# A change to a kernel

A Trainium2 kernel in raw Bass. Each change is traced through the code before it is run; then its result is given, and at the end why.

## The inputs

From the reference program:

~~~python
D_MODEL = 1024
BATCH = 1
SEQ = 256
DEPTH = 1
HEAD_DIM = 64
MIX_WIDTH = D_MODEL
A_HEADS = (MIX_WIDTH // 2) // HEAD_DIM
A_KV_HEADS = 2
B_HEADS = (MIX_WIDTH - A_HEADS * HEAD_DIM) // HEAD_DIM
B_KV_HEADS = 2
A_W = A_HEADS * HEAD_DIM
A_KV_W = A_KV_HEADS * HEAD_DIM
B_W = B_HEADS * HEAD_DIM
B_KV_W = B_KV_HEADS * HEAD_DIM
IN_WIDTH = A_W + 2 * A_KV_W + B_W + 2 * B_KV_W
Q_BLOCK = 128
WINDOW = 128
GRID_W = 64
ROPE_THETA = 10000.0
REL_BUCKETS = 32
REL_MAX_DIST = 128
N_GROUPS = 4
EXPERTS_PER_GROUP = 8
TOP_K = 2
D_EXPERT = D_MODEL // 2
EPS = 1e-6
NEG_INF = -1e30
kernel_name = "hymba_axial_window_hmoe_encoder"
_drawn_inputs = setup_inputs
def setup_inputs(seed: int = 0) -> dict:
    key = jax.random.key(seed)
    ks = jax.random.split(key, 20)
    L, D, F = DEPTH, D_MODEL, D_EXPERT
    G, E = N_GROUPS, EXPERTS_PER_GROUP
    nrm = lambda k, shape, scale: jax.random.normal(k, shape, jnp.float32) * scale
    return {
        "x": nrm(ks[0], (BATCH, SEQ, D), 1.0),
        "norm1_g": 1.0 + nrm(ks[1], (L, D), 0.02),
        "w_in": nrm(ks[2], (L, D, IN_WIDTH), D ** -0.5),
        "qn_g": 1.0 + nrm(ks[3], (L, HEAD_DIM), 0.02),
        "kn_g": 1.0 + nrm(ks[4], (L, HEAD_DIM), 0.02),
        "sink": nrm(ks[5], (L, B_HEADS), 0.5),
        "rel_bias": nrm(ks[6], (REL_BUCKETS, B_HEADS), 0.5),
        "gnorm_a": 1.0 + nrm(ks[7], (L, A_W), 0.02),
        "gnorm_b": 1.0 + nrm(ks[8], (L, B_W), 0.02),
        "w_o": nrm(ks[9], (L, MIX_WIDTH, D), MIX_WIDTH ** -0.5),
        "norm2_g": 1.0 + nrm(ks[10], (L, D), 0.02),
        "w_group": nrm(ks[11], (L, D, G), D ** -0.5),
        "b_group": nrm(ks[12], (L, G), 0.01),
        "w_expert": nrm(ks[13], (L, D, G * E), D ** -0.5),
        "b_expert": nrm(ks[14], (L, G * E), 0.01),
        "w_gate": nrm(ks[15], (L, G, E, D, F), D ** -0.5),
        "w_up": nrm(ks[16], (L, G, E, D, F), D ** -0.5),
        "w_down": nrm(ks[17], (L, G, E, F, D), F ** -0.5),
        "final_g": 1.0 + nrm(ks[18], (D,), 0.02),
    }
def setup_inputs(seed=0):
    import zlib
    import numpy as np
    out = dict(_drawn_inputs(seed))
    spreads = {}
    factors = {'kn_g': 4.1,
     'sink': 8.0,
     'gnorm_a': 9.588,
     'gnorm_b': 10.763,
     'b_group': 26.473,
     'b_expert': 34.55,
     'final_g': 8.332,
     'norm2_g': 4.556}
    for name, (base, spread) in spreads.items():
        noise = np.random.default_rng([zlib.crc32(name.encode()), seed]).standard_normal(out[name].shape)
        drawn = base * np.exp(spread * noise) if base else spread * noise
        out[name] = __import__('jax').numpy.asarray(drawn.astype(out[name].dtype))
    for name, factor in factors.items():
        out[name] = (out[name] * factor).astype(out[name].dtype)
    return out
~~~

## The kernel

This version passes the check below. Parts that the changes do not touch are left out, as marked.

~~~python
from contextlib import ExitStack
import numpy as np
import concourse.bass as bass
from concourse import mybir
F32 = mybir.dt.float32
I32 = mybir.dt.int32
BF16 = mybir.dt.bfloat16
ALU = mybir.AluOpType
ACT = mybir.ActivationFunctionType
AX_X = mybir.AxisListType.X
P = 128
D = 1024
S = 256
TT = S // P
HD = 64
KC = D // P
IN_W = 1536
WINDOW = 128
BUCKETS = 32
GRID_W = 64
GROUPS, PER_GROUP = 4, 8
EXPERTS = GROUPS * PER_GROUP
F = D // 2
FC = F // P
EPS = 1e-6
NEG = -1e30
CAP = 64
HALF_CAP = CAP // 2
SLOT = 4096
RING = 11
PIECES = FC
FIXED = 4
SORTED_PAIRS = 2
PAIR_UNITS = FIXED // 2 + SORTED_PAIRS
QUAD_UNITS = (EXPERTS - 2 * PAIR_UNITS) // 4
UNITS = PAIR_UNITS + QUAD_UNITS
C_ID, C_UP, C_ONE, C_IOTA = 0, 128, 256, 384
C_ORD = C_IOTA + CAP
C_TIE = C_ORD + 8
C_TIE_COL = C_TIE + EXPERTS
C_E_COL = C_TIE_COL + 1
C_ALL = C_E_COL + 1
def shape_constants():
# ... lines 44 to 51 left out
    col = np.tile(np.arange(GRID_W), S // GRID_W).astype(np.float32)[:, None] * inv
    ang = np.concatenate([row, row, col, col], -1).reshape(TT, P, HD).transpose(1, 0, 2)
    sign = np.tile(np.repeat(np.array([-1.0, 1.0], np.float32), half // 2), 2)
# ... lines 55 to 69 left out
def bcast(ap, axis, n):
    v = ap.unsqueeze(axis)
    shape = list(v.shape)
    shape[axis] = n
    return v.broadcast_to(shape)
def fill_slot(f):
    return f % RING
def fill_count(f):
    return f // RING + 1
def ways(u):
    return 2 if u < PAIR_UNITS else 4
def first_expert(u):
    return 2 * u if u < PAIR_UNITS else 2 * PAIR_UNITS + 4 * (u - PAIR_UNITS)
def fill_at(u, m, a):
    return 3 * first_expert(u) + ways(u) * m + a
FILLED_BY = {fill_at(u, m, a): (u, m) for u in range(UNITS) for m in range(3) for a in range(ways(u))}
def build_encoder(nc, x, norm1_g, w_in, qn_g, kn_g, sink, rel_bias, gnorm_a, gnorm_b, w_o, norm2_g,
                  w_group, b_group, w_expert, b_expert, w_gate, w_up, w_down, final_g, consts, rope, onehot, out):
    bias_line = nc.dram_tensor("bias_line", [8, 4 * P], F32, kind="Internal").ap()
# ... lines 89 to 95 left out
    with ExitStack() as ctx:
        def sb(name, cols, dt=F32, parts=P):
            return ctx.enter_context(nc.sbuf_tensor(name, [parts, cols], dt))
        def sem(name):
            return ctx.enter_context(nc.semaphore(name))
# ... lines 101 to 103 left out
        region_q = sb("region_q", 2560)
        region_t = sb("region_t", 2560)
        region_v = sb("region_v", TT * 4 * 65)
        cst = sb("cst", C_ALL)
        g2b = sb("g2b", D)
        stat = sb("stat", 212)
        ident = cst[:, C_ID:C_ID + P]
        upper = cst[:, C_UP:C_UP + P]
        ones = cst[:, C_ONE:C_ONE + P]
        iota1 = cst[:, C_IOTA:C_IOTA + CAP]
        order8 = cst[:, C_ORD:C_ORD + 8]
        tie_row = cst[0:EXPERTS, C_TIE:C_TIE + EXPERTS]
        tie_col = cst[0:EXPERTS, C_TIE_COL:C_TIE_COL + 1]
# ... lines 117 to 148 left out
        pick = region_q[:, 1536:1792].rearrange("p (t s) -> p t s", t=TT)
# ... lines 150 to 152 left out
        hn = region_t[:, 0:2048].rearrange("p (t c k) -> p t c k", t=TT, c=KC)
# ... lines 154 to 164 left out
        router_b = sb("router_b", 36)
        sink_b = sb("sink_b", 8)
        rank1 = sb("rank1", TT * EXPERTS)[:].rearrange("p (t e) -> p t e", t=TT)
        weight = sb("weight", TT * EXPERTS)[:].rearrange("p (t e) -> p t e", t=TT)
# ... lines 169 to 184 left out
        ss2, rstd2 = stat[:, 200:202], stat[:, 202:204]
        ssf, rstdf = stat[:, 204:208], stat[:, 208:210]
        HALVES = [(t, slice(512 * half, 512 * half + 512)) for t in range(TT) for half in range(2)]
        at = [0]
        def scratch(n):
            at[0] += n
            return region_q[:, at[0] - n:at[0]]
        logits = scratch(TT * 36).rearrange("p (t n) -> p t n", t=TT)
        gmax, gsum, gw, top = scratch(TT), scratch(TT), scratch(TT), scratch(TT)
        m1, m2, e2, w1, w2 = (scratch(TT) for _ in range(5))
        g_off = scratch(TT * 4).rearrange("p (t n) -> p t n", t=TT)
        g_exp = scratch(TT * 4).rearrange("p (t n) -> p t n", t=TT)
        g_hot = scratch(TT * 4).rearrange("p (t n) -> p t n", t=TT)
        el_masked = scratch(TT * 32)
        el, first_e, hot1, hot2, w8, eq8 = (scratch(TT * 8).rearrange("p (t n) -> p t n", t=TT) for _ in range(6))
        chosen = scratch(TT * 32).rearrange("p (t e) -> p t e", t=TT)
        over_max = scratch(1)
        wide_e, wide_hot = scratch(1), scratch(EXPERTS)
        counts, cap_e, above_cap = scratch(EXPERTS), scratch(EXPERTS), scratch(EXPERTS)
        key_row, key_col, place = scratch(EXPERTS), scratch(1), scratch(1)
# ... lines 205 to 207 left out
        rank_s, weight_s = sorted_rw[:, 0], sorted_rw[:, 1]
        assert at[0] <= 1024
        ps = [ctx.enter_context(nc.psum_tensor(f"bank{b}", [P, 512], F32)) for b in range(8)]
        GATE, UP, GD0, GD1, TR, PW, SC0, SC1 = range(8)
# ... lines 212 to 224 left out
        sso_ready, ro_ready, mix_turned, mixT_ready, projected, h_added = map(sem, ("sso_ready", "ro_ready", "mix_turned", "mixT_ready", "projected", "h_added"))
        ss2_ready, rstd2_ready, hn_ready, h_turned, hTr_act, hTr_dve, routed, gexp_ready, e2_ready, router_ready = map(
            sem, ("ss2_ready", "rstd2_ready", "hn_ready", "h_turned", "hTr_act", "hTr_dve", "routed", "gexp_ready", "e2_ready", "router_ready"))
        gexp_asked, e2_asked, chosen_ready, ranked, flag_ready = map(sem, ("gexp_asked", "e2_asked", "chosen_ready", "ranked", "flag_ready"))
        k_squared, ssk_ready, hg_ready = map(sem, ("k_squared", "ssk_ready", "hg_ready"))
        dve_chain, pool_chain = sem("dve_chain"), sem("pool_chain")
        pick_ready, gathered, picks_turned, xg_act, xg_dve = map(sem, ("pick_ready", "gathered", "picks_turned", "xg_act", "xg_dve"))
        gate_done, up_done, silu_done, act_done, act_turned, hT_ready = map(sem, ("gate_done", "up_done", "silu_done", "act_done", "act_turned", "hT_ready"))
        down_done, y_ready, place_ready, scattered, sc_free = map(sem, ("down_done", "y_ready", "place_ready", "scattered", "sc_free"))
        ov_turned, ov_nT, ov_free, ov_in, ov_gu, ov_silu, ov_act, ov_act_turned, ov_hT, ov_y, ov_added = map(
# ... lines 235 to 239 left out
        KV, QB, QA = range(3)
        STEPS = [(g, jg, qt) for g in (1, 0) for qt in range(TT) for jg in range(2)]
        block = ctx.enter_context(nc.Block())
        @block.sync
        def _(sp):
            sp.dma_start(cst[:], consts).then_inc(consts_in, 16)
            for t, arrived in enumerate((x_in, x1_in)):
                sp.dma_start(h[:, t, :], x_t[t]).then_inc(arrived, 16)
# ... lines 248 to 259 left out
            def load(u, m, a, expert):
                f = fill_at(u, m, a)
                s = fill_slot(f)
                src = (gate_e, up_e, down_e)[m]
                sp.dma_start(slots[s], src[bass.ds(expert, 1)].rearrange("a p n -> (a p) n")).then_inc(slot_in[s], 16)
            def wait_used(f):
                u, m = FILLED_BY[f - RING]
                sp.wait_ge((gate_done, up_done, down_done)[m], (u + 1) * (2 if m == 2 else 1))
# ... lines 268 to 286 left out
            def order_of(u):
                e0 = first_expert(u)
                return [sp.value_load(expert_at[0:1, e0 + a:e0 + a + 1], min_val=0, max_val=EXPERTS - 1) for a in range(ways(u))]
# ... lines 290 to 332 left out
        def _(pool):
            n = [0]
            def link(ins):
                n[0] += 1
                ins.then_inc(pool_chain, 1)
                pool.wait_ge(pool_chain, n[0])
            def rstd(dst, src, width, cols, ready):
                link(pool.tensor_scalar(dst, src, 1.0 / width, EPS, ALU.mult, ALU.add))
                pool.tensor_tensor(dst, dst, neg_half[:, 0:cols], ALU.pow).then_inc(ready, 1)
# ... lines 342 to 377 left out
            link(pool.tensor_tensor(k2, k2, k_tmp, ALU.add))
            pool.tensor_tensor(k2, k2, bcast(rk, 3, HD), ALU.mult).then_inc(k_roped, 1)
            for t in range(TT):
                pool.wait_ge(qkv_cut, 5 + t)
# ... lines 382 to 389 left out
            pool.wait_ge(g2_in, 16)
            pool.wait_ge(scored, 8)
            for t in range(TT):
                pool.wait_ge(ss2_ready, t + 1)
                rstd(rstd2[:, t:t + 1], ss2[:, t:t + 1], D, 1, rstd2_ready)
                pool.tensor_tensor(hn[:, t].rearrange("p c k -> p k c"), h[:, t, :].rearrange("p (k c) -> p k c", c=KC),
                                   g2b[:].rearrange("p (k c) -> p k c", c=KC), ALU.mult).then_inc(hg_ready, 1)
            for t in range(TT):
                pool.wait_ge(ssf_ready, 2 * t + 2)
                link(pool.tensor_tensor(rstdf[:, t:t + 1], ssf[:, 2 * t:2 * t + 1], ssf[:, 2 * t + 1:2 * t + 2], ALU.add))
                rstd(rstdf[:, t:t + 1], rstdf[:, t:t + 1], D, 1, rstdf_ready)
        @block.scalar
        def _(act):
# ... lines 403 to 406 left out
            act.dma_start(sink_b[:], sink[0].partition_broadcast(P)).then_inc(router_in, 16)
            act.dma_start(router_b[:, 0:4], b_group[0].partition_broadcast(P)).then_inc(router_in, 16)
            act.dma_start(router_b[:, 4:36], b_expert[0].partition_broadcast(P)).then_inc(router_in, 16)
            act.wait_ge(line_ready, 1)
            act.activation(line_sb, ps[7][0:8, :], ACT.Copy).then_inc(line_cut, 1)
# ... lines 412 to 458 left out
            def cut_probs(s):
                act.wait_ge(probs_turned, 2 * s + 2)
                if s >= 2:
                    act.wait_ge(weighted_v, s - 1)
                act.activation(probsT[:, s % 2, 1], ps[5][:].rearrange("p (l q) -> p l q", l=4), ACT.Copy).then_inc(probsT_act, 1)
            def square_o(g, t, k):
                act.wait_ge(o_ready, k)
                w = o_sb[:, t, 512 * g:512 * g + 512]
                if (g, t) != (1, 0):
                    act.wait_ge(sso_ready, 2 * (1 - g) + t)
                act.activation(o_junk, w, ACT.Square, accum_out=sso[:, g, t:t + 1]).then_inc(sso_ready, 1)
# ... lines 470 to 494 left out
            for k, (t, b) in enumerate(((0, 0), (0, 1), (1, 0))):
                act.wait_ge(h_turned, k + 1)
                act.activation(hTr[:, 4 * b:4 * b + 4, t * P:(t + 1) * P], ps[4 + 2 * t + b][:].rearrange("p (c t) -> p c t", c=4),
                               ACT.Copy).then_inc(hTr_act, 1)
            act.wait_ge(h_added, 8)
            act.wait_ge(ss2_ready, 1)
            act.activation(h_junk, h[:, 1, :], ACT.Square, accum_out=ss2[:, 1:2]).then_inc(ss2_ready, 1)
            for t in range(TT):
                act.wait_ge(rstd2_ready, t + 1)
                act.wait_ge(hg_ready, t + 1)
                act.activation(hn[:, t], hn[:, t], ACT.Copy, scale=rstd2[:, t:t + 1]).then_inc(hn_ready, 1)
            act.wait_ge(gexp_asked, 1)
            act.activation(g_exp, g_off, ACT.Exp).then_inc(gexp_ready, 1)
            act.wait_ge(e2_asked, 1)
            act.activation(e2, m2, ACT.Exp).then_inc(e2_ready, 1)
            act.dma_start(final_gb, final_g.partition_broadcast(P)).then_inc(final_g_in, 16)
            def gathered_out(i):
                act.wait_ge(gathered, 2 * i + 1)
                act.activation(xgT[:, 0:4, :], ps[GD0][:].rearrange("p (c s) -> p c s", c=4), ACT.Copy).then_inc(xg_act, 1)
            def silu(i):
                act.wait_ge(gate_done, i + 1)
                if i > 0:
                    act.wait_ge(act_done, i)
                act.activation(silu_sb, ps[GATE][:], ACT.Silu).then_inc(silu_done, 1)
            def down_out(i):
                act.wait_ge(scattered, 4 * i + 4)
                for half in range(2):
                    act.wait_ge(down_done, 2 * i + 1 + half)
                    act.activation(y_slots[:, 512 * half:512 * half + 512], ps[GD0 + half][:], ACT.Copy).then_inc(y_ready, 1)
# ... lines 524 to 544 left out
        def _(dve):
            n = [0]
            def link(ins):
                n[0] += 1
                ins.then_inc(dve_chain, 1)
                dve.wait_ge(dve_chain, n[0])
# ... lines 551 to 587 left out
            def cut_probs(s):
                dve.wait_ge(probs_turned, 2 * s + 1)
                if s >= 2:
                    dve.wait_ge(weighted_v, s - 1)
                dve.tensor_copy(probsT[:, s % 2, 0], ps[4][:].rearrange("p (l q) -> p l q", l=4)).then_inc(probsT_dve, 1)
# ... lines 593 to 607 left out
            def mix_out(g, t, k, bank=7):
                dve.wait_ge(mix_turned, k)
                dve.tensor_tensor(mixT[:, 1 - g, t], ps[bank][:].rearrange("p (c t) -> p c t", c=4),
                                  bcast(gT[:, 8 + 4 * g:12 + 4 * g], 2, P), ALU.mult).then_inc(mixT_ready, 1)
            def add_projection(g, t, half, k, bank):
                dve.wait_ge(projected, k)
                if g == 0:
                    dve.wait_ge(h_added, 4)
                part = h[:, t, 512 * half:512 * half + 512]
                dve.scalar_tensor_tensor(part, ps[bank][:], ro[:, g, t:t + 1], part, ALU.mult, ALU.add).then_inc(h_added, 1)
            def turn_out(k, t):
                dve.wait_ge(qk_turned, k)
                dve.tensor_copy(qkT[:, 0:4, t * P:(t + 1) * P], ps[7][:].rearrange("p (b t) -> p b t", b=4)).then_inc(qkT_ready, 1)
# ... lines 621 to 680 left out
            dve.tensor_copy(hTr[:, 4:8, P:2 * P], ps[7][:].rearrange("p (c t) -> p c t", c=4)).then_inc(hTr_dve, 1)
            dve.wait_ge(rstd2_ready, 2)
            dve.wait_ge(routed, 1)
            for t in range(TT):
                last = dve.scalar_tensor_tensor(logits[:, t, :], ps[2][:, 36 * t:36 * t + 36], rstd2[:, t:t + 1], router_b[:],
                                                ALU.mult, ALU.add)
            link(last)
            gl = logits[:, :, 0:4]
            link(dve.tensor_reduce(gmax, gl, AX_X, ALU.max))
            link(dve.tensor_tensor(g_off, gl, bcast(gmax, 2, 4), ALU.subtract))
            link(dve.tensor_scalar(g_hot, g_off, 0.0, None, ALU.is_equal))
            link(dve.tensor_tensor(g_hot, g_hot, bcast(order8[:, 0:4], 1, TT), ALU.mult))
            dve.tensor_reduce(top, g_hot, AX_X, ALU.max).then_inc(gexp_asked, 1)
            dve.wait_ge(gexp_asked, 1)
            link(dve.tensor_tensor(g_hot, g_hot, bcast(top, 2, 4), ALU.is_equal))
            picked = el_masked.rearrange("p (t g e) -> p t g e", t=TT, g=GROUPS)
            for t in range(TT):
                last = dve.tensor_tensor(picked[:, t], logits[:, t, 4:36].rearrange("p (g e) -> p g e", g=GROUPS),
                                         bcast(g_hot[:, t, :], 2, PER_GROUP), ALU.mult)
            link(last)
            link(dve.tensor_reduce(el, el_masked.rearrange("p (t g e) -> p t e g", t=TT, g=GROUPS), AX_X, ALU.add))
            link(dve.tensor_reduce(m1, el, AX_X, ALU.max))
            link(dve.tensor_tensor(el, el, bcast(m1, 2, 8), ALU.subtract))
            def first_of(hot, source, value):
                if value is None:
                    link(dve.tensor_scalar(eq8, source, 0.0, None, ALU.is_equal))
                else:
                    link(dve.tensor_tensor(eq8, source, bcast(value, 2, 8), ALU.is_equal))
                link(dve.tensor_tensor(eq8, eq8, bcast(order8, 1, TT), ALU.mult))
                link(dve.tensor_reduce(top, eq8, AX_X, ALU.max))
                link(dve.tensor_tensor(hot, eq8, bcast(top, 2, 8), ALU.is_equal))
            first_of(hot1, el, None)
            link(dve.scalar_tensor_tensor(first_e, hot1, NEG, el, ALU.mult, ALU.add))
            dve.tensor_reduce(m2, first_e, AX_X, ALU.max).then_inc(e2_asked, 1)
            dve.wait_ge(e2_asked, 1)
            first_of(hot2, first_e, m2)
            link(dve.tensor_tensor(eq8, hot1, hot2, ALU.add))
            for t in range(TT):
                last = dve.tensor_tensor(chosen[:, t, :].rearrange("p (g e) -> p g e", g=GROUPS),
                                         bcast(g_hot[:, t, :], 2, PER_GROUP), bcast(eq8[:, t, :], 1, GROUPS), ALU.mult)
            last.then_inc(chosen_ready, 1)
            dve.wait_ge(gexp_ready, 1)
            link(dve.tensor_reduce(gsum, g_exp, AX_X, ALU.add))
            link(dve.reciprocal(gw, gsum))
            dve.wait_ge(e2_ready, 1)
            link(dve.tensor_scalar(w1, e2, 1.0, None, ALU.add))
            link(dve.reciprocal(w1, w1))
            link(dve.tensor_tensor(w1, w1, gw, ALU.mult))
            link(dve.tensor_tensor(w2, w1, e2, ALU.mult))
            dve.tensor_tensor(w8, hot1, bcast(w1, 2, 8), ALU.mult)
            link(dve.tensor_tensor(hot2, hot2, bcast(w2, 2, 8), ALU.mult))
            link(dve.tensor_tensor(w8, w8, hot2, ALU.add))
            for t in range(TT):
                last = dve.tensor_tensor(weight[:, t, 0:32].rearrange("p (g e) -> p g e", g=GROUPS),
                                         bcast(g_hot[:, t, :], 2, PER_GROUP), bcast(w8[:, t, :], 1, GROUPS), ALU.mult)
            link(last)
            dve.wait_ge(ranked, 1)
            link(dve.scalar_tensor_tensor(rank1, ps[1][:, 0:64].rearrange("p (t e) -> p t e", t=TT), 1.0, chosen,
                                          ALU.add, ALU.mult))
            def make_picks(ranks, weights, e0, n_e, chain_at):
                r1, wt = ranks[:, :, bass.ds(e0, n_e)], weights[:, :, bass.ds(e0, n_e)]
                to = pick.rearrange("p t (a s) -> p t a s", a=n_e)
                to_w = pick_w.rearrange("p t (a s) -> p t a s", a=n_e)
                rows = P // n_e
                dve.tensor_tensor(to, bcast(bcast(iota1[:, 0:rows], 1, n_e), 1, TT), bcast(r1, 3, rows), ALU.is_equal).then_inc(dve_chain, 1)
                dve.wait_ge(dve_chain, chain_at)
                dve.tensor_tensor(to_w, to, bcast(wt, 3, rows), ALU.mult).then_inc(pick_ready, 1)
            def gathered_out(i):
                dve.wait_ge(gathered, 2 * i + 2)
                dve.tensor_copy(xgT[:, 4:8, :], ps[GD1][:].rearrange("p (c s) -> p c s", c=4)).then_inc(xg_dve, 1)
            def hT_out(i):
                dve.wait_ge(act_turned, i + 1)
                dve.tensor_copy(hT, ps[TR][:].rearrange("p (c s) -> p c s", c=FC)).then_inc(hT_ready, 1)
            def product(i):
                dve.wait_ge(silu_done, i + 1)
                dve.wait_ge(up_done, i + 1)
                dve.tensor_tensor(act_sb, silu_sb, ps[UP][:], ALU.mult).then_inc(act_done, 1)
            def add_outputs(i):
                for k in range(4):
                    dve.wait_ge(scattered, 4 * i + k + 5)
                    part = h[:, k // 2, 512 * (k % 2):512 * (k % 2) + 512]
                    dve.tensor_tensor(part, part, ps[SC0 + k % 2][:], ALU.add).then_inc(sc_free, 1)
            def places_out(i):
                dve.wait_ge(picks_turned, i + 1)
                dve.wait_ge(scattered, 4 * i + 4)
                dve.tensor_copy(place_w, ps[PW][:, 0:256]).then_inc(place_ready, 1)
            make_picks(rank1, weight, 0, 2, n[0] + 1)
            n[0] += 1
            dve.engine_nop().then_inc(sc_free, 2)
            dve.tensor_copy(counts, ps[1][:, 64:96])
            dve.tensor_tensor(key_row[0:EXPERTS], ps[1][0:EXPERTS, 64:96], tie_row, ALU.add)
            link(dve.tensor_tensor(key_col[0:EXPERTS], ps[1][0:EXPERTS, 96:97], tie_col, ALU.add))
            link(dve.tensor_tensor(key_above[0:EXPERTS], key_row[0:EXPERTS],
                                   key_col[0:EXPERTS].broadcast_to([EXPERTS, EXPERTS]), ALU.is_ge))
            link(dve.tensor_reduce(place[0:EXPERTS], key_above[0:EXPERTS], AX_X, ALU.add))
# ... lines 776 to 778 left out
            dve.tensor_tensor(place_hot[0:EXPERTS], iota1[0:EXPERTS, 0:EXPERTS],
                              place[0:EXPERTS].broadcast_to([EXPERTS, EXPERTS]), ALU.is_equal).then_inc(places_ready, 1)
            gathered_out(0)
            dve.wait_ge(ordered, 1)
            dve.tensor_copy(expert_at[:], ps[SC1][0:1, 128:128 + EXPERTS]).then_inc(order_ready, 1)
            dve.wait_ge(picks_turned, 1)
            make_picks(rank1, weight, 2, 2, n[0] + 1)
            n[0] += 1
            dve.wait_ge(ranks_sorted, 1)
            dve.tensor_copy(sorted_rw, ps[SC1][:, 0:128].rearrange("p (w t e) -> p w t e", w=2, t=TT)).then_inc(sorted_ready, 1)
            dve.wait_ge(sorted_ready, 1)
# ... lines 790 to 792 left out
            link(dve.tensor_tensor(above_cap, counts, cap_e, ALU.subtract))
            link(dve.tensor_reduce(over_max, above_cap, AX_X, ALU.max))
            dve.tensor_scalar(over_flag[0:1, 0:1], over_max[0:1, :], 0.0, None, ALU.is_gt).then_inc(flag_ready, 1)
            product(0)
            places_out(0)
            base = n[0]
            def unit_step(i):
                hT_out(i - 1)
                gathered_out(i)
                dve.wait_ge(picks_turned, i + 1)
                make_picks(rank_s, weight_s, first_expert(i + 1), ways(i + 1), base + i)
                product(i)
                add_outputs(i - 1)
                places_out(i)
            for i in range(1, UNITS - 1):
                unit_step(i)
            n[0] = base + UNITS - 2
            hT_out(UNITS - 2)
            gathered_out(UNITS - 1)
            product(UNITS - 1)
# ... lines 813 to 845 left out
        def _(pe):
# ... lines 847 to 851 left out
            def turn(dst, srcs, done):
                for k, src in enumerate(srcs):
                    last = pe.transpose(dst[:, k * P:k * P + src.shape[0]], src, ident[0:src.shape[0], 0:src.shape[0]])
                last.then_inc(done, 1)
# ... lines 856 to 863 left out
            def qkv(t, n, c, bank):
                if n == KV:
                    cols = w_in_sb[:, c, 512:1536].rearrange("p (g w) -> p g w", w=256)[:, 0::3, :]
                else:
                    cols = w_in_sb[:, c, 768:1280] if n == QB else w_in_sb[:, c, 0:512]
                return pe.matmul(ps[bank][:], xT[:, c, t * P:(t + 1) * P], cols, start=(c == 0), stop=(c == KC - 1))
# ... lines 870 to 879 left out
            def global_q(t, chunks):
                for c in chunks:
                    last = qkv(t, QA, c, 7)
                if c == KC - 1:
                    last.then_inc(qkv_done, 1)
            def pair_cols(t, b):
                return qk[:, t, 2 * b:2 * b + 2, :].rearrange("p a d -> p (a d)")
# ... lines 887 to 903 left out
            def turn_probs(s):
                pe.wait_ge(probs_ready, s + 1)
                for kt in range(TT):
                    if s >= 1:
                        pe.wait_ge((probsT_dve, probsT_act)[kt], s)
                    for l in range(4):
                        last = pe.transpose(ps[4 + kt][:, l * P:(l + 1) * P], probs[:, s % 2, l, kt * P:(kt + 1) * P], ident)
                    last.then_inc(probs_turned, 1)
            def weigh_v(s):
                g, jg, qt = STEPS[s]
                pe.wait_ge(probsT_dve, s + 1)
                pe.wait_ge(probsT_act, s + 1)
                if s >= 1:
                    pe.wait_ge(o_ready, s)
                for l in range(4):
                    for kt in range(TT):
                        last = pe.matmul(ps[6][:, 65 * l:65 * l + 65], probsT[:, s % 2, kt, l, :],
                                         v_sb[:, kt, 2 * g + l // 2, :], start=(kt == 0), stop=(kt == TT - 1))
                last.then_inc(weighted_v, 1)
            def turn_mix(g, t, bank):
                pe.wait_ge(o_ready, 4 * (1 - g) + 2 * t + 2)
                turn(ps[bank], [o_sb[:, t, 512 * g + c * P:512 * g + (c + 1) * P] for c in range(4)], mix_turned)
            def project(g, t, half, bank):
                for c in range(4 * g, 4 * g + 4):
                    last = pe.matmul(ps[bank][:], mixT[:, 1 - g, t, c - 4 * g, :], w_o_sb[g][:, c - 4 * g, 512 * half:512 * half + 512],
                                     start=(c == 4 * g), stop=(c == 4 * g + 3))
                last.then_inc(projected, 1)
                return last
# ... lines 932 to 988 left out
            def turn_h(t, b):
                pe.wait_ge(h_added, 5 + 2 * t + b)
                turn(ps[4 + 2 * t + b], [h[:, t, c * P:(c + 1) * P] for c in range(4 * b, 4 * b + 4)], h_turned)
            def router_logits(t, chunks):
                for c in chunks:
                    last = pe.matmul(ps[2][:, 36 * t:36 * t + 36], hTr[:, c, t * P:(t + 1) * P], router_w[:, c, :],
                                     start=(c == 0), stop=(c == KC - 1))
                return last
# ... lines 997 to 1005 left out
            router_logits(1, range(0, 4))
            pe.wait_ge(hTr_dve, 1)
            router_logits(1, range(4, 8)).then_inc(routed, 1)
            pe.wait_ge(chosen_ready, 1)
            pe.matmul(ps[1][:, 0:32], upper, chosen[:, 0, :], start=True, stop=True)
            pe.matmul(ps[1][:, 32:64], upper, chosen[:, 1, :], start=True, stop=False)
            pe.matmul(ps[1][:, 32:64], ones, chosen[:, 0, :], start=False, stop=True)
            pe.matmul(ps[1][:, 64:96], ones, chosen[:, 0, :], start=True, stop=False)
            pe.matmul(ps[1][:, 64:96], ones, chosen[:, 1, :], start=False, stop=True)
            pe.matmul(ps[1][0:EXPERTS, 96:97], chosen[:, 0, :], ones[:, 0:1], start=True, stop=False)
            pe.matmul(ps[1][0:EXPERTS, 96:97], chosen[:, 1, :], ones[:, 0:1], start=False, stop=True).then_inc(ranked, 1)
            def gather_half(i, b):
                if b == 0:
                    pe.wait_ge(pick_ready, i + 1)
                for c in range(4):
                    for t in range(TT):
                        last = pe.matmul(ps[GD0 + b][:, c * P:(c + 1) * P], hn[:, t, 4 * b + c, :], pick[:, t, :],
                                         start=(t == 0), stop=(t == TT - 1))
                last.then_inc(gathered, 1)
            def turn_picks(i):
                if i > 0:
                    pe.wait_ge(place_ready, i)
                for t in range(TT):
                    last = pe.transpose(ps[PW][:, t * P:(t + 1) * P], pick_w[:, t, :], ident)
                last.then_inc(picks_turned, 1)
            def expert_rows(n_e, a):
                return slice(P // n_e * a, P // n_e * (a + 1))
            def landed(f):
                pe.wait_ge(slot_in[fill_slot(f)], 16 * fill_count(f))
            def products(i, n_e, f, bank, done, pieces=None):
                pe.wait_ge(xg_act, i + 1)
                pe.wait_ge(xg_dve, i + 1)
                for a in range(n_e):
                    landed(f + a)
# ... lines 1040 to 1047 left out
            def turn_act(i):
                pe.wait_ge(act_done, i + 1)
                for c in range(FC):
                    last = pe.transpose(ps[TR][:, c * P:(c + 1) * P], act_c[:, c, :], ident)
                last.then_inc(act_turned, 1)
            def down_chunk(n_e, f, half, c):
                for a in range(n_e):
                    rows = expert_rows(n_e, a)
                    last = pe.matmul(ps[GD0 + half][rows, :], hT[:, c, rows],
                                     slots[fill_slot(f + a)][:, c * D + 512 * half:c * D + 512 * half + 512],
                                     start=(c == 0), stop=(c == FC - 1))
                return last
            def down(i, n_e, f, after):
                pe.wait_ge(hT_ready, i + 1)
                for a in range(n_e):
                    landed(f + a)
                for half in range(2):
                    pe.wait_ge((xg_act, xg_dve)[half], after + 1)
                    for c in range(FC):
                        last = down_chunk(n_e, f, half, c)
                    last.then_inc(down_done, 1)
            def scatter(i):
                pe.wait_ge(y_ready, 2 * i + 2)
                pe.wait_ge(place_ready, i + 1)
                for k in range(4):
                    pe.wait_ge(sc_free, 4 * i + k + 1)
                    last = pe.matmul(ps[SC0 + k % 2][:], place_w[:, (k // 2) * P:(k // 2 + 1) * P],
                                     y_slots[:, 512 * (k % 2):512 * (k % 2) + 512], start=True, stop=True)
                    last.then_inc(scattered, 1)
                return last
# ... lines 1078 to 1152 left out
_INS = ["x", "norm1_g", "w_in", "qn_g", "kn_g", "sink", "rel_bias", "gnorm_a", "gnorm_b", "w_o", "norm2_g",
        "w_group", "b_group", "w_expert", "b_expert", "w_gate", "w_up", "w_down", "final_g"]
def kernel(**inputs):
# ... lines 1156 to 1163 left out
    for name, value in every:
        a = _np.ascontiguousarray(value)
        arrays[f"in_{name}_dram"] = a
        args.append(nc.dram_tensor(f"in_{name}_dram", a.shape, _mybir.dt.from_np(a.dtype), kind="ExternalInput").ap())
    out = nc.dram_tensor("out_dram", (1, S, D), F32, kind="ExternalOutput").ap()
# ... lines 1169 to 1172 left out
~~~

## The check

Each version is built for the chip and then run in the instruction-level simulator with its race detector on. The run must end, and the outputs must be finite and agree with the reference within bounds. A version can fail by a data race, a semaphore race, a deadlock, NaN or inf, wrong values, a read of memory that it has not written, or a refusal by the build. The simulator fills memory that was never written with NaN and refuses most reads of bytes that still belong to an earlier tile.

## Change 1, to the kernel above

~~~diff
--- before.py
+++ after.py
@@ -190,14 +190,12 @@
             at[0] += n
             return region_q[:, at[0] - n:at[0]]
         logits = scratch(TT * 36).rearrange("p (t n) -> p t n", t=TT)
-        gmax, gsum, gw, top = scratch(TT), scratch(TT), scratch(TT), scratch(TT)
-        m1, m2, e2, w1, w2 = (scratch(TT) for _ in range(5))
-        g_off = scratch(TT * 4).rearrange("p (t n) -> p t n", t=TT)
-        g_exp = scratch(TT * 4).rearrange("p (t n) -> p t n", t=TT)
-        g_hot = scratch(TT * 4).rearrange("p (t n) -> p t n", t=TT)
-        el_masked = scratch(TT * 32)
-        el, first_e, hot1, hot2, w8, eq8 = (scratch(TT * 8).rearrange("p (t n) -> p t n", t=TT) for _ in range(6))
-        chosen = scratch(TT * 32).rearrange("p (t e) -> p t e", t=TT)
+        gmax, gsum, gw, g_top = scratch(TT), scratch(TT), scratch(TT), scratch(TT)
+        g_off, g_exp, g_hot, g_share = (scratch(TT * GROUPS).rearrange("p (t g) -> p t g", t=TT) for _ in range(4))
+        m1, m2, top, e2, w1, w2 = (scratch(TT * GROUPS).rearrange("p (t g) -> p t g", t=TT) for _ in range(6))
+        rest, hot1, hot2, tied, w_first, w_second = (scratch(TT * EXPERTS).rearrange("p (t g e) -> p t g e", t=TT, g=GROUPS)
+                                                     for _ in range(6))
+        chosen = scratch(TT * EXPERTS).rearrange("p (t e) -> p t e", t=TT)
         over_max = scratch(1)
         wide_e, wide_hot = scratch(1), scratch(EXPERTS)
         counts, cap_e, above_cap = scratch(EXPERTS), scratch(EXPERTS), scratch(EXPERTS)
@@ -225,10 +223,11 @@
         sso_ready, ro_ready, mix_turned, mixT_ready, projected, h_added = map(sem, ("sso_ready", "ro_ready", "mix_turned", "mixT_ready", "projected", "h_added"))
         ss2_ready, rstd2_ready, hn_ready, h_turned, hTr_act, hTr_dve, routed, gexp_ready, e2_ready, router_ready = map(
             sem, ("ss2_ready", "rstd2_ready", "hn_ready", "h_turned", "hTr_act", "hTr_dve", "routed", "gexp_ready", "e2_ready", "router_ready"))
-        gexp_asked, e2_asked, chosen_ready, ranked, flag_ready = map(sem, ("gexp_asked", "e2_asked", "chosen_ready", "ranked", "flag_ready"))
+        gexp_asked, e2_asked, chosen_ready, ranked, counted, flag_ready = map(sem, ("gexp_asked", "e2_asked", "chosen_ready", "ranked", "counted", "flag_ready"))
         k_squared, ssk_ready, hg_ready = map(sem, ("k_squared", "ssk_ready", "hg_ready"))
         dve_chain, pool_chain = sem("dve_chain"), sem("pool_chain")
-        pick_ready, gathered, picks_turned, xg_act, xg_dve = map(sem, ("pick_ready", "gathered", "picks_turned", "xg_act", "xg_dve"))
+        pick_ready, pick_w_ready, gathered, picks_turned, xg_act, xg_dve = map(
+            sem, ("pick_ready", "pick_w_ready", "gathered", "picks_turned", "xg_act", "xg_dve"))
         gate_done, up_done, silu_done, act_done, act_turned, hT_ready = map(sem, ("gate_done", "up_done", "silu_done", "act_done", "act_turned", "hT_ready"))
         down_done, y_ready, place_ready, scattered, sc_free = map(sem, ("down_done", "y_ready", "place_ready", "scattered", "sc_free"))
         ov_turned, ov_nT, ov_free, ov_in, ov_gu, ov_silu, ov_act, ov_act_turned, ov_hT, ov_y, ov_added = map(
@@ -390,10 +389,11 @@
             pool.wait_ge(g2_in, 16)
             pool.wait_ge(scored, 8)
             for t in range(TT):
+                pool.wait_ge(h_added, 6 + 2 * t)
+                pool.tensor_tensor(hn[:, t].rearrange("p c k -> p k c"), h[:, t, :].rearrange("p (k c) -> p k c", c=KC),
+                                   g2b[:].rearrange("p (k c) -> p k c", c=KC), ALU.mult).then_inc(hg_ready, 1)
                 pool.wait_ge(ss2_ready, t + 1)
                 rstd(rstd2[:, t:t + 1], ss2[:, t:t + 1], D, 1, rstd2_ready)
-                pool.tensor_tensor(hn[:, t].rearrange("p c k -> p k c"), h[:, t, :].rearrange("p (k c) -> p k c", c=KC),
-                                   g2b[:].rearrange("p (k c) -> p k c", c=KC), ALU.mult).then_inc(hg_ready, 1)
             for t in range(TT):
                 pool.wait_ge(ssf_ready, 2 * t + 2)
                 link(pool.tensor_tensor(rstdf[:, t:t + 1], ssf[:, 2 * t:2 * t + 1], ssf[:, 2 * t + 1:2 * t + 2], ALU.add))
@@ -506,7 +506,7 @@
             act.wait_ge(gexp_asked, 1)
             act.activation(g_exp, g_off, ACT.Exp).then_inc(gexp_ready, 1)
             act.wait_ge(e2_asked, 1)
-            act.activation(e2, m2, ACT.Exp).then_inc(e2_ready, 1)
+            act.activation(e2, e2, ACT.Exp).then_inc(e2_ready, 1)
             act.dma_start(final_gb, final_g.partition_broadcast(P)).then_inc(final_g_in, 16)
             def gathered_out(i):
                 act.wait_ge(gathered, 2 * i + 1)
@@ -681,70 +681,81 @@
             dve.tensor_copy(hTr[:, 4:8, P:2 * P], ps[7][:].rearrange("p (c t) -> p c t", c=4)).then_inc(hTr_dve, 1)
             dve.wait_ge(rstd2_ready, 2)
             dve.wait_ge(routed, 1)
+            def mark(ins):
+                n[0] += 1
+                ins.then_inc(dve_chain, 1)
+                return n[0]
+            def after(k):
+                dve.wait_ge(dve_chain, k)
             for t in range(TT):
-                last = dve.scalar_tensor_tensor(logits[:, t, :], ps[2][:, 36 * t:36 * t + 36], rstd2[:, t:t + 1], router_b[:],
-                                                ALU.mult, ALU.add)
-            link(last)
-            gl = logits[:, :, 0:4]
-            link(dve.tensor_reduce(gmax, gl, AX_X, ALU.max))
-            link(dve.tensor_tensor(g_off, gl, bcast(gmax, 2, 4), ALU.subtract))
-            link(dve.tensor_scalar(g_hot, g_off, 0.0, None, ALU.is_equal))
-            link(dve.tensor_tensor(g_hot, g_hot, bcast(order8[:, 0:4], 1, TT), ALU.mult))
-            dve.tensor_reduce(top, g_hot, AX_X, ALU.max).then_inc(gexp_asked, 1)
+                k = mark(dve.scalar_tensor_tensor(logits[:, t, :], ps[2][:, 36 * t:36 * t + 36], rstd2[:, t:t + 1], router_b[:],
+                                                  ALU.mult, ALU.add))
+            gl = logits[:, :, 0:GROUPS]
+            el = logits[:, :, GROUPS:GROUPS + EXPERTS].rearrange("p t (g e) -> p t g e", g=GROUPS)
+            orders = bcast(bcast(order8, 1, GROUPS), 1, TT)
+            after(k)
+            k_max = mark(dve.tensor_reduce(m1, el, AX_X, ALU.max))
+            k_g = mark(dve.tensor_reduce(gmax, gl, AX_X, ALU.max))
+            after(k_max)
+            k_tied = mark(dve.tensor_tensor(tied, el, bcast(m1, 3, PER_GROUP), ALU.is_equal))
+            after(k_g)
+            dve.tensor_tensor(g_off, gl, bcast(gmax, 2, GROUPS), ALU.subtract).then_inc(gexp_asked, 1)
+            after(k_tied)
+            k_tied = mark(dve.tensor_tensor(tied, tied, orders, ALU.mult))
             dve.wait_ge(gexp_asked, 1)
-            link(dve.tensor_tensor(g_hot, g_hot, bcast(top, 2, 4), ALU.is_equal))
-            picked = el_masked.rearrange("p (t g e) -> p t g e", t=TT, g=GROUPS)
-            for t in range(TT):
-                last = dve.tensor_tensor(picked[:, t], logits[:, t, 4:36].rearrange("p (g e) -> p g e", g=GROUPS),
-                                         bcast(g_hot[:, t, :], 2, PER_GROUP), ALU.mult)
-            link(last)
-            link(dve.tensor_reduce(el, el_masked.rearrange("p (t g e) -> p t e g", t=TT, g=GROUPS), AX_X, ALU.add))
-            link(dve.tensor_reduce(m1, el, AX_X, ALU.max))
-            link(dve.tensor_tensor(el, el, bcast(m1, 2, 8), ALU.subtract))
-            def first_of(hot, source, value):
-                if value is None:
-                    link(dve.tensor_scalar(eq8, source, 0.0, None, ALU.is_equal))
-                else:
-                    link(dve.tensor_tensor(eq8, source, bcast(value, 2, 8), ALU.is_equal))
-                link(dve.tensor_tensor(eq8, eq8, bcast(order8, 1, TT), ALU.mult))
-                link(dve.tensor_reduce(top, eq8, AX_X, ALU.max))
-                link(dve.tensor_tensor(hot, eq8, bcast(top, 2, 8), ALU.is_equal))
-            first_of(hot1, el, None)
-            link(dve.scalar_tensor_tensor(first_e, hot1, NEG, el, ALU.mult, ALU.add))
-            dve.tensor_reduce(m2, first_e, AX_X, ALU.max).then_inc(e2_asked, 1)
-            dve.wait_ge(e2_asked, 1)
-            first_of(hot2, first_e, m2)
-            link(dve.tensor_tensor(eq8, hot1, hot2, ALU.add))
-            for t in range(TT):
-                last = dve.tensor_tensor(chosen[:, t, :].rearrange("p (g e) -> p g e", g=GROUPS),
-                                         bcast(g_hot[:, t, :], 2, PER_GROUP), bcast(eq8[:, t, :], 1, GROUPS), ALU.mult)
-            last.then_inc(chosen_ready, 1)
+            k_g = mark(dve.scalar_tensor_tensor(g_hot, g_off, 0.0, bcast(order8[:, 0:GROUPS], 1, TT), ALU.is_equal, ALU.mult))
+            after(k_tied)
+            k_top = mark(dve.tensor_reduce(top, tied, AX_X, ALU.max))
+            after(k_g)
+            k_g = mark(dve.tensor_reduce(g_top, g_hot, AX_X, ALU.max))
+            after(k_top)
+            k_hot = mark(dve.tensor_tensor(hot1, tied, bcast(top, 3, PER_GROUP), ALU.is_equal))
+            after(k_g)
+            k_g = mark(dve.tensor_tensor(g_hot, g_hot, bcast(g_top, 2, GROUPS), ALU.is_equal))
+            after(k_hot)
+            k_rest = mark(dve.scalar_tensor_tensor(rest, hot1, NEG, el, ALU.mult, ALU.add))
+            after(k_rest)
+            k_max = mark(dve.tensor_reduce(m2, rest, AX_X, ALU.max))
+            after(k_max)
+            k_tied = mark(dve.tensor_tensor(tied, rest, bcast(m2, 3, PER_GROUP), ALU.is_equal))
+            dve.tensor_tensor(e2, m2, m1, ALU.subtract).then_inc(e2_asked, 1)
+            after(k_tied)
+            k_tied = mark(dve.tensor_tensor(tied, tied, orders, ALU.mult))
+            after(k_tied)
+            k_top = mark(dve.tensor_reduce(top, tied, AX_X, ALU.max))
+            after(k_top)
+            k_hot = mark(dve.tensor_tensor(hot2, tied, bcast(top, 3, PER_GROUP), ALU.is_equal))
+            after(k_hot)
+            k_both = mark(dve.tensor_tensor(tied, hot1, hot2, ALU.add))
+            after(k_both)
+            dve.tensor_tensor(chosen.rearrange("p t (g e) -> p t g e", g=GROUPS), tied, bcast(g_hot, 3, PER_GROUP),
+                              ALU.mult).then_inc(chosen_ready, 1)
             dve.wait_ge(gexp_ready, 1)
-            link(dve.tensor_reduce(gsum, g_exp, AX_X, ALU.add))
-            link(dve.reciprocal(gw, gsum))
+            k_g = mark(dve.tensor_reduce(gsum, g_exp, AX_X, ALU.add))
             dve.wait_ge(e2_ready, 1)
-            link(dve.tensor_scalar(w1, e2, 1.0, None, ALU.add))
-            link(dve.reciprocal(w1, w1))
-            link(dve.tensor_tensor(w1, w1, gw, ALU.mult))
-            link(dve.tensor_tensor(w2, w1, e2, ALU.mult))
-            dve.tensor_tensor(w8, hot1, bcast(w1, 2, 8), ALU.mult)
-            link(dve.tensor_tensor(hot2, hot2, bcast(w2, 2, 8), ALU.mult))
-            link(dve.tensor_tensor(w8, w8, hot2, ALU.add))
-            for t in range(TT):
-                last = dve.tensor_tensor(weight[:, t, 0:32].rearrange("p (g e) -> p g e", g=GROUPS),
-                                         bcast(g_hot[:, t, :], 2, PER_GROUP), bcast(w8[:, t, :], 1, GROUPS), ALU.mult)
-            link(last)
+            k_w = mark(dve.tensor_scalar(w1, e2, 1.0, None, ALU.add))
+            after(k_g)
+            k_g = mark(dve.reciprocal(gw, gsum))
+            after(k_w)
+            k_w = mark(dve.reciprocal(w1, w1))
+            after(k_g)
+            k_g = mark(dve.tensor_tensor(g_share, g_hot, bcast(gw, 2, GROUPS), ALU.mult))
+            after(k_g)
+            k_w = mark(dve.tensor_tensor(w1, w1, g_share, ALU.mult))
+            dve.wait_ge(chosen_ready, 1)
             dve.wait_ge(ranked, 1)
             link(dve.scalar_tensor_tensor(rank1, ps[1][:, 0:64].rearrange("p (t e) -> p t e", t=TT), 1.0, chosen,
                                           ALU.add, ALU.mult))
-            def make_picks(ranks, weights, e0, n_e, chain_at):
-                r1, wt = ranks[:, :, bass.ds(e0, n_e)], weights[:, :, bass.ds(e0, n_e)]
+            def make_picks(ranks, e0, n_e):
+                to = pick.rearrange("p t (a s) -> p t a s", a=n_e)
+                rows = P // n_e
+                dve.tensor_tensor(to, bcast(bcast(iota1[:, 0:rows], 1, n_e), 1, TT), bcast(ranks[:, :, bass.ds(e0, n_e)], 3, rows),
+                                  ALU.is_equal).then_inc(pick_ready, 1)
+            def weigh_picks(i, weights, e0, n_e):
                 to = pick.rearrange("p t (a s) -> p t a s", a=n_e)
                 to_w = pick_w.rearrange("p t (a s) -> p t a s", a=n_e)
-                rows = P // n_e
-                dve.tensor_tensor(to, bcast(bcast(iota1[:, 0:rows], 1, n_e), 1, TT), bcast(r1, 3, rows), ALU.is_equal).then_inc(dve_chain, 1)
-                dve.wait_ge(dve_chain, chain_at)
-                dve.tensor_tensor(to_w, to, bcast(wt, 3, rows), ALU.mult).then_inc(pick_ready, 1)
+                dve.wait_ge(pick_ready, i + 1)
+                dve.tensor_tensor(to_w, to, bcast(weights[:, :, bass.ds(e0, n_e)], 3, P // n_e), ALU.mult).then_inc(pick_w_ready, 1)
             def gathered_out(i):
                 dve.wait_ge(gathered, 2 * i + 2)
                 dve.tensor_copy(xgT[:, 4:8, :], ps[GD1][:].rearrange("p (c s) -> p c s", c=4)).then_inc(xg_dve, 1)
@@ -764,12 +775,19 @@
                 dve.wait_ge(picks_turned, i + 1)
                 dve.wait_ge(scattered, 4 * i + 4)
                 dve.tensor_copy(place_w, ps[PW][:, 0:256]).then_inc(place_ready, 1)
-            make_picks(rank1, weight, 0, 2, n[0] + 1)
-            n[0] += 1
+            make_picks(rank1, 0, 2)
             dve.engine_nop().then_inc(sc_free, 2)
-            dve.tensor_copy(counts, ps[1][:, 64:96])
-            dve.tensor_tensor(key_row[0:EXPERTS], ps[1][0:EXPERTS, 64:96], tie_row, ALU.add)
-            link(dve.tensor_tensor(key_col[0:EXPERTS], ps[1][0:EXPERTS, 96:97], tie_col, ALU.add))
+            k_w = mark(dve.tensor_tensor(w2, w1, e2, ALU.mult))
+            k_first = mark(dve.tensor_tensor(w_first, hot1, bcast(w1, 3, PER_GROUP), ALU.mult))
+            after(k_w)
+            k_second = mark(dve.tensor_tensor(w_second, hot2, bcast(w2, 3, PER_GROUP), ALU.mult))
+            after(k_second)
+            link(dve.tensor_tensor(weight.rearrange("p t (g e) -> p t g e", g=GROUPS), w_first, w_second, ALU.add))
+            weigh_picks(0, weight, 0, 2)
+            dve.wait_ge(counted, 1)
+            dve.tensor_copy(counts, ps[TR][:, 0:32])
+            dve.tensor_tensor(key_row[0:EXPERTS], ps[TR][0:EXPERTS, 0:32], tie_row, ALU.add)
+            link(dve.tensor_tensor(key_col[0:EXPERTS], ps[TR][0:EXPERTS, 32:33], tie_col, ALU.add))
             link(dve.tensor_tensor(key_above[0:EXPERTS], key_row[0:EXPERTS],
                                    key_col[0:EXPERTS].broadcast_to([EXPERTS, EXPERTS]), ALU.is_ge))
             link(dve.tensor_reduce(place[0:EXPERTS], key_above[0:EXPERTS], AX_X, ALU.add))
@@ -782,8 +800,8 @@
             dve.wait_ge(ordered, 1)
             dve.tensor_copy(expert_at[:], ps[SC1][0:1, 128:128 + EXPERTS]).then_inc(order_ready, 1)
             dve.wait_ge(picks_turned, 1)
-            make_picks(rank1, weight, 2, 2, n[0] + 1)
-            n[0] += 1
+            make_picks(rank1, 2, 2)
+            weigh_picks(1, weight, 2, 2)
             dve.wait_ge(ranks_sorted, 1)
             dve.tensor_copy(sorted_rw, ps[SC1][:, 0:128].rearrange("p (w t e) -> p w t e", w=2, t=TT)).then_inc(sorted_ready, 1)
             dve.wait_ge(sorted_ready, 1)
@@ -793,20 +811,20 @@
             link(dve.tensor_tensor(above_cap, counts, cap_e, ALU.subtract))
             link(dve.tensor_reduce(over_max, above_cap, AX_X, ALU.max))
             dve.tensor_scalar(over_flag[0:1, 0:1], over_max[0:1, :], 0.0, None, ALU.is_gt).then_inc(flag_ready, 1)
+            dve.wait_ge(flag_ready, 1)
             product(0)
             places_out(0)
-            base = n[0]
             def unit_step(i):
                 hT_out(i - 1)
                 gathered_out(i)
                 dve.wait_ge(picks_turned, i + 1)
-                make_picks(rank_s, weight_s, first_expert(i + 1), ways(i + 1), base + i)
+                make_picks(rank_s, first_expert(i + 1), ways(i + 1))
+                weigh_picks(i + 1, weight_s, first_expert(i + 1), ways(i + 1))
                 product(i)
                 add_outputs(i - 1)
                 places_out(i)
             for i in range(1, UNITS - 1):
                 unit_step(i)
-            n[0] = base + UNITS - 2
             hT_out(UNITS - 2)
             gathered_out(UNITS - 1)
             product(UNITS - 1)
@@ -1006,14 +1024,16 @@
             router_logits(1, range(0, 4))
             pe.wait_ge(hTr_dve, 1)
             router_logits(1, range(4, 8)).then_inc(routed, 1)
+            for _ in range(4):
+                pe.matmul(ps[0][:, 0:448], ident, cst[:, 0:448], start=True, stop=True)
             pe.wait_ge(chosen_ready, 1)
             pe.matmul(ps[1][:, 0:32], upper, chosen[:, 0, :], start=True, stop=True)
             pe.matmul(ps[1][:, 32:64], upper, chosen[:, 1, :], start=True, stop=False)
-            pe.matmul(ps[1][:, 32:64], ones, chosen[:, 0, :], start=False, stop=True)
-            pe.matmul(ps[1][:, 64:96], ones, chosen[:, 0, :], start=True, stop=False)
-            pe.matmul(ps[1][:, 64:96], ones, chosen[:, 1, :], start=False, stop=True)
-            pe.matmul(ps[1][0:EXPERTS, 96:97], chosen[:, 0, :], ones[:, 0:1], start=True, stop=False)
-            pe.matmul(ps[1][0:EXPERTS, 96:97], chosen[:, 1, :], ones[:, 0:1], start=False, stop=True).then_inc(ranked, 1)
+            pe.matmul(ps[1][:, 32:64], ones, chosen[:, 0, :], start=False, stop=True).then_inc(ranked, 1)
+            pe.matmul(ps[TR][:, 0:32], ones, chosen[:, 0, :], start=True, stop=False)
+            pe.matmul(ps[TR][:, 0:32], ones, chosen[:, 1, :], start=False, stop=True)
+            pe.matmul(ps[TR][0:EXPERTS, 32:33], chosen[:, 0, :], ones[:, 0:1], start=True, stop=False)
+            pe.matmul(ps[TR][0:EXPERTS, 32:33], chosen[:, 1, :], ones[:, 0:1], start=False, stop=True).then_inc(counted, 1)
             def gather_half(i, b):
                 if b == 0:
                     pe.wait_ge(pick_ready, i + 1)
@@ -1023,6 +1043,7 @@
                                          start=(t == 0), stop=(t == TT - 1))
                 last.then_inc(gathered, 1)
             def turn_picks(i):
+                pe.wait_ge(pick_w_ready, i + 1)
                 if i > 0:
                     pe.wait_ge(place_ready, i)
                 for t in range(TT):
~~~

### Trace

1. The diff, in order.
- Scratch: new `g_top`, `g_share`; `m1, m2, top, e2, w1, w2` become [t, g]; `rest, hot1, hot2, tied, w_first, w_second` become [t, g, e].
- Semaphores `counted`, `pick_w_ready` added.
- Pool: the `hn` product moves ahead of `rstd`, behind `h_added` 6 + 2t.
- ACT: `e2` exponentiated in place.
- DVE: router rewritten with `mark`/`after`; picks split into `make_picks` and `weigh_picks`; weights formed after the first pick; counts read from `ps[TR]`; `flag_ready` wait added; `base` removed.
- PE: four matmuls into `ps[0]`; counts go to bank 4; `ranked` moves earlier; `turn_picks` waits `pick_w_ready`.

2. Does scratch fit? logits 72, four pairs 8, four g-tiles 32, six [t, g] 48, six [t, g, e] 384, chosen 64: 608. Then 1 + 33 + 96 + 34 gives 772 in printed lines. Lines 205 to 207 are left out; they supply `key_above`, `place_hot`, `sorted_rw`. At 32 + 32 + 128 the total is 964 columns against `assert at[0] <= 1024`. That split is an estimate, so the total cannot be closed exactly. Earlier users of those columns: the first scratch write follows `rstd2_ready` 2 and `routed` 1, so both norm squares and all reads by the router matmuls have finished.

3. Pool. `h_added` counts four g = 1 additions, then g = 0 in order: 6 closes t = 0, 8 closes t = 1, the same arithmetic as `turn_h` with 5 + 2t + b. So h is final when read. ACT scales `hn` only after both `rstd2_ready` t+1 and `hg_ready` t+1. Could `hn[:, 1]` now overwrite something ACT's `h_junk` still uses? The definition of `h_junk` is left out. The `hn[:, 0]` write could already overlap ACT's t = 1 square in the old order; `hn[:, 1]` could not, so this pair is newly concurrent and stays unseen.

4. DVE maxima, with c the chain count on entry. Logits mark c+1, c+2; wait c+2. `m1` c+3, `gmax` c+4. Wait c+3, then `tied` c+5; wait c+4, then `g_off`. The Trainium skill's PSUM page calls the VectorE queue strict FIFO, and the vector page says a same-engine read after write still needs a semaphore; each consumer here has one. With in-order increments, c+3 cannot be supplied by a later instruction. Shapes: `el` is [p, 2, 4, 8] with steps 36, 8, 1; `bcast(m1, 3, 8)` and `orders` match.

5. Next links. `tied * orders` waits c+5 and marks c+6. `g_hot` follows `gexp_asked` and marks c+7. `top` c+8 waits c+6; `g_top` c+9 waits c+7; `hot1` c+10 waits c+8; `g_hot` equality c+11 waits c+9; `rest` c+12 waits c+10; `m2` c+13 waits c+12. The second `tied` c+14 comes after c+13, so `hot1`, which read the old `tied`, is done. `e2 = m2 - m1` has both inputs. The later `tied`, `top`, `hot2`, `tied` steps, c+15 to c+18, each wait for the one before. `chosen` waits c+18, which covers `g_hot` at c+11.

6. Values. Ties in `tied` become order values, and the largest names the first maximum, as `first_of` did. `hot1 * NEG + el` leaves unpicked logits unchanged. `exp(m2 - m1)` is at most 1. Groups not picked get `g_share` 0, so `w1`, and then `w2 = w1 * e2`, vanish there. The formula is the old one for the picked group.

7. Weights. With d the count before: `gsum` d+1, `w1 = e2 + 1` d+2, `gw` d+3, reciprocal d+4, `g_share` d+5, product d+6. Waiting d+5 also covers d+4. The `rank1` link waits past d+6. `w2` and `w_first` follow; `w_second` waits for `w2`; `after(k_second)` covers all; `weight` is linked before `weigh_picks(0, ...)`. ACT's in-place `e2` sits between `e2_asked` and `e2_ready`.

8. PE bank use. `cst[:, 0:448]` ends at C_ORD = 448, all loaded constants; 448 fp32 fit one bank. At that point `hTr_dve` 1 has been met, behind `turn_h` and `h_added` 8, so DVE's projection reads are over. Any ACT read of `ps[0]` before then lies in left-out lines (exps). The next visible user of bank 0 is the gate product on PE itself.

9. Bank 4 held `turn_h(0, 0)`, read by ACT into `hTr`; `router_logits` needs that copy, though its wait is left out. Counts use 0:32, closed before 32:33 starts, so the clear by `start=True` over the bank harms no open sum. `ranked` fires after bank 1 is complete, so DVE reads bank 1 while PE writes bank 4: different banks. `counted` sits on the last matmul, before the DVE read.

10. Who overwrites bank 4? `turn_act(0)` waits `act_done` 1, raised by `product(0)`, which is behind the `key_col` link on DVE. Bank 1 is next written by the up product, behind `xg_dve` 1, which comes after the linked `rank1`. Whether some left-out PE line sorts through TR cannot be told; printed sort results come from `ps[SC1]`.

11. Picks. Unit 0: `pick_ready` 1 releases the gather; `weigh_picks` waits 1 and raises `pick_w_ready` 1; `turn_picks(0)` waits 1. Unit 1: `gathered_out(0)` needs `gathered` 2, so PE has finished with `pick`; `picks_turned` 1 frees `pick_w`. In a middle step, i = 5, `gathered` 12 and `picks_turned` 6 precede pick 6. The last, i = UNITS - 2, makes pick UNITS - 1 and both semaphores reach UNITS. DVE never waits on the turn of a pick it has not weighed, so no cycle appears.

12. Does PE read `weight` for sorting before it exists now? `weight` moved behind `pick_ready` 1. The sorting lines are left out. `turn_picks(0)` waits `pick_w_ready` 1 and `places_ready` also lies after the `weight` link, so a reader behind either is ordered; one behind `pick_ready` alone would not be.

13. `n[0]` no longer needs `base`, since `make_picks` no longer increments `dve_chain`; later links continue from the true count. The `flag_ready` wait follows its own increment on DVE.

14. Forecast: no printed line shows a fault. The riskiest new access is the late `weight` write against the sort and `turn_picks`, closed in print by `pe.wait_ge(pick_w_ready, i + 1)`. Second is the counts in `ps[TR]`, closed by `counted` and `act_done`. Remaining doubt is in unseen aliasing of `h_junk` and unseen sort lines, where a data race would come first.

Verdict before the run: it passes the check (chance of passing: 72 in 100).

### Result

The version passed the check. It also gave the right result on a Trainium2 chip.

## Why change 1 passed

A near version failed with a data race:

~~~text
RaceCondition: Single-core race (core 0)
WRITE(region_q) without proper synchronization with prior op READ(region_q) which is DVE instruction #179, but this WRITE is only synchronized with DVE instructions through #178.
Prior Instruction I-1454 : DVE TensorScalarPtr wait:S[dve_chain]>=64 out=[dt.int32@over_flag_set:[[1, 1], [1, 1]]] in=[dt.float32@region_q_set+608:[[2560, 1], [1, 1]], 0] op0=AluOpType.is_gt reverse0=False op1=AluOpType.bypass reverse1=False apply_transpose=False is_tensor_scalar_addr=False is_scalar_tensor_tensor=False is_tensor_tensor_scan=False negate_second_output=False  update:S[flag_ready]++1
[cut]
~~~

From that version to this one:

~~~diff
--- before.py
+++ after.py
@@ -812,4 +812,5 @@
             link(dve.tensor_reduce(over_max, above_cap, AX_X, ALU.max))
             dve.tensor_scalar(over_flag[0:1, 0:1], over_max[0:1, :], 0.0, None, ALU.is_gt).then_inc(flag_ready, 1)
+            dve.wait_ge(flag_ready, 1)
             product(0)
             places_out(0)
~~~

The easiest place to break is the reuse of `region_q` columns just after the overflow test. With the wider router scratch, `over_max` sits at float column 608 (72 + 8 + 32 + 48 + 384 + 64); before the change the same sum gave 338. The test reads `over_max` and increments only `flag_ready`.

In the near version nothing on DVE waited for that. The message names this TensorScalarPtr as DVE #179, reading `region_q_set+608`, and says a write to `region_q` was ordered only through #178. The last wait was `dve_chain` >= 64, the `over_max` reduction. Only DVE waits on `dve_chain` in the printed lines, so the writer is likely the next DVE write, in `product(0)` or `places_out(0)`; the write itself is cut, and the columns of `act_sb` and `place_w` are not printed.

`dve.wait_ge(flag_ready, 1)` makes DVE wait for that read before either write. The deciding rule comes from the message: issue order on DVE does not order a read before a later overlapping write. The kernel before the change had no such wait; likely its column 338 lay outside the written tile. The near version on a chip: not run. The Trainium skill measures a stale same-engine read after a write.

The trace in hindsight. The forecast was right. Step 13 meets the deciding line, "The `flag_ready` wait follows its own increment on DVE", but closes only a hang; it never asks which later write reuses the column of `over_max`. Step 2 had reached its offset, 608, which the message confirms, and checked only earlier users of those columns.

Step 2's 964 columns rested on an estimate for `key_above`, `place_hot` and `sorted_rw`; steps 3, 8, 9, 10 and 12 left doubts on omitted lines. The pass shows that the build accepted the scratch total, and that no race was reported over `h_junk`, bank 0, bank 4 or a sort that reads `weight`.

To carry over. When a change resizes scratch carved from a shared region, recompute the offset of every later temporary, and for the last reader of each find the wait that orders it before the next write to those columns, on the same engine too.
